# A change to a kernel

A Trainium2 kernel in raw Bass. Each change is traced through the code before it is run; then its result is given, and at the end why.

## The inputs

From the reference program:

~~~python
D_MODEL = 1024
BATCH = 1
SEQ = 512
DEPTH = 1
CHUNK = 64
EPS = 1e-6
A_HEADS = 8
A_KV_HEADS = 2
A_HEAD_DIM = 64
A_GROUP = A_HEADS // A_KV_HEADS
A_WINDOW = 128
A_WINDOW_CHUNKS = A_WINDOW // CHUNK
REL_BUCKETS = 32
REL_MAX_DIST = 128
B_HEADS = 4
B_KEY_DIM = 128
B_VAL_DIM = 128
B_CONV = 4
B_CONV_CH = 2 * B_HEADS * B_KEY_DIM + B_HEADS * B_VAL_DIM
MEM_LEN = 256
X_HEADS = 4
X_HEAD_DIM = 128
N_GROUPS = 4
EXPERTS_PER_GROUP = 8
N_EXPERTS = N_GROUPS * EXPERTS_PER_GROUP
TOP_K_IN_GROUP = 2
D_EXPERT = 256
IN_SIZES = (A_HEADS * A_HEAD_DIM, A_KV_HEADS * A_HEAD_DIM, A_KV_HEADS * A_HEAD_DIM,
            B_HEADS * B_KEY_DIM, B_HEADS * B_KEY_DIM, B_HEADS * B_VAL_DIM, B_HEADS * B_VAL_DIM,
            B_HEADS, B_HEADS, D_MODEL, D_MODEL)
IN_COLS = sum(IN_SIZES)
kernel_name = "hybrid_swa_gdn_hmoe_block"
~~~

The reference program's inputs, by name, type and shape:

~~~text
x: float32 [1, 512, 1024]
mem: float32 [1, 256, 1024]
rel_bias_table: float32 [32, 8]
norm_mix_g: float32 [1, 1024]
w_in: float32 [1, 1024, 4872]
a_sink: float32 [1, 8]
b_conv_w: float32 [1, 4, 1536]
b_A_log: float32 [1, 4]
b_dt_bias: float32 [1, 4]
b_norm_g: float32 [1, 128]
w_up_a: float32 [1, 512, 1024]
w_up_b: float32 [1, 512, 1024]
w_out: float32 [1, 1024, 1024]
norm_x_g: float32 [1, 1024]
norm_mem_g: float32 [1, 1024]
w_cq: float32 [1, 1024, 512]
w_ck: float32 [1, 1024, 512]
w_cv: float32 [1, 1024, 512]
w_co: float32 [1, 512, 1024]
norm_ffn_g: float32 [1, 1024]
w_group_router: float32 [1, 1024, 4]
b_group_router: float32 [1, 4]
w_expert_router: float32 [1, 1024, 32]
b_expert_router: float32 [1, 32]
w_exp_gate: float32 [1, 32, 1024, 256]
w_exp_up: float32 [1, 32, 1024, 256]
w_exp_down: float32 [1, 32, 256, 1024]
norm_final_g: float32 [1024]
~~~

## The kernel

This version passes the check below. Parts that the changes do not touch are left out, as marked.

~~~python
from contextlib import ExitStack
import numpy as np
import concourse.bass as bass
from concourse import mybir
F32 = mybir.dt.float32
I32 = mybir.dt.int32
ALU = mybir.AluOpType
ACT = mybir.ActivationFunctionType
AX = mybir.AxisListType.X
P = 128
T = 512
NT = T // P
D = 1024
KD = D // P
EPS = 1e-6
A_HEADS, A_DIM, WIN = 8, 64, 64
A_KEYS = 3 * WIN
BIAS_W = 192
B_HEADS = 4
X_HEADS = 4
MEM = 256
NM = MEM // P
BUCKETS = 32
EXPERTS, GROUPS, PER_GROUP, FE = 32, 4, 8, 256
CAP = 64
ROUNDS = T // CAP
ROUND_SLOTS = CAP * EXPERTS
SLOTS = T * EXPERTS
PAD_TOKEN = 1 << 20
LEVELS = [1, 2, 4, 8, 16, 32, 64]
BANKS = 8
RING = 3
CHUNK_W = 2048
UNROLL = 6
EARLY = 4
EW = 2 * KD * FE + 2 * D
TURNS, REST = divmod(EXPERTS, UNROLL)
DEEP = 3
BIG = 1e30
C_AQ, C_AK, C_BQ, C_BZ, C_AB, C_GA, C_GB = 0, 512, 768, 2304, 2816, 2824, 3848
K_ID, K_INCL, K_STRICT, K_ONES, K_M1T, K_LEVEL = 0, 1, 2, 3, 4, 5
K_COLS = (K_LEVEL + len(LEVELS)) * P
K_IOTA = K_COLS
K_BASE = K_IOTA + EXPERTS
K_GIOTA = K_BASE + EXPERTS
K_BUCKET = K_GIOTA + GROUPS
K_ALL = K_BUCKET + BIAS_W
# ... lines 48 to 73 left out
def job_order():
    jobs = [("vec",)] + [("hT", "mix", t, q) for t in range(NT) for q in range(2)]
# ... lines 76 to 84 left out
    def chunk_pair(a, b):
        out = []
        for kind in ("G", "kk", "qk", "tA", "tk", "tAT", "tv"):
            out += [(kind, a), (kind, b)]
        for n in range(1, len(LEVELS)):
            out += [("P", a, n), ("P", b, n)]
            for c in (a, b):
                if n < len(LEVELS) - 1:
                    out.append(("XP", c, n))
                out.append(("PX", c, n))
        out += [("w", a), ("w", b)]
        for c in (a, b):
            out.append(("u", c))
            if c:
                out.append(("o1", c))
            out.append(("o2", c))
            if c < NT - 1:
                out.append(("S", c))
        return out + [("ty", a), ("ty", b)]
    delta = chunk_pair(0, 1) + chunk_pair(2, 3)
    other = []
    gates = [("ga", f) for f in range(8)]
    for t in range(NT):
        other += [("sc", t, g) for g in range(4)] + gates[2 * t:2 * t + 1]
        other += [("pt", t, g) for g in range(4 if t else 2)] + gates[2 * t + 1:2 * t + 2] + [("pv", t)]
    n = 0
    for k, job in enumerate(delta):
        jobs.append(job)
        while n < len(other) and n * len(delta) < (k + 1) * len(other):
            jobs.append(other[n])
            n += 1
    jobs += [("gb", f) for f in range(8)]
    jobs += [("hT", "mem", t, q) for t in range(NM) for q in range(2)]
    jobs += [("ck", 0), ("ck", 1)]
    jobs += [(k, f) for f in range(8) for k in ("ua", "ub")]
    jobs += [("wo", q, tp) for q in range(4) for tp in range(2)]
    jobs += [("cv", 0), ("cv", 1)]
    jobs += [("hT", "x", t, q) for t in range(NT) for q in range(2)]
    jobs += [("cq", h) for h in range(X_HEADS)]
    jobs += [job for stage, t in [("xs", 0), ("xs", 1), ("xp", 0), ("xs", 2), ("xv", 0), ("xp", 1), ("xs", 3), ("xv", 1),
                                  ("xp", 2), ("co", 0), ("xv", 2), ("xp", 3), ("co", 1), ("xv", 3), ("co", 2)]
             for job in ([(stage, t)] if stage == "xv" else [(stage, t, 0), (stage, t, 1)])]
    ffn = [[("hT", "ffn", t, q) for q in range(2)] for t in range(NT)]
    jobs += ffn[0] + [("rt", 0), ("co", 3, 0)] + ffn[1] + [("co", 3, 1), ("rt", 1)] + ffn[2] + [("rt", 2)]
    jobs += ffn[3] + [("rt", 3), ("pos",)]
    return jobs
ON_ACT = {"tAT", "w", "u", "ty", "ga", "gb", "pt", "pv", "aq", "ak", "av", "ck", "cv", "cq", "xs", "xp", "xv"}
def emptied_by(job):
    return "act" if job[0] in ON_ACT or job[:2] == ("hT", "ffn") else "dve"
def chunks_of(job):
    k = job[0]
    if k == "conv":
        return [("w_in", C_BQ + 256 * (job[1] // 2))]
    if k == "z":
        return [("w_in", C_BZ + 256 * job[1])]
    if k == "aq":
        return [("w_in", C_AQ), ("w_in", C_AQ + 256)]
    if k in ("ak", "av"):
        return [("w_in", C_AK)]
    if k == "ga":
        return [("w_in", C_GA + 256 * (job[1] // 2))]
    if k == "gb":
        return [("w_in", C_GB + 256 * (job[1] // 2))]
    if k in ("ua", "ub"):
        return [(k, 512 * (job[1] // 4))]
    if k == "wo":
        return [("wo", 256 * job[1])]
    if k == "ck":
        return [("ck", 256 * job[1])]
    if k == "cv":
        return [("cv", 0), ("cv", 256)]
    if k == "cq":
        return [("cq", 256 * (job[1] // 2))]
    if k == "co":
        return [("co", 512 * job[2])]
    return []
def program(nc, x, mem, rel_bias_table, norm_mix_g, w_in, a_sink, b_conv_w, b_A_log, b_dt_bias, b_norm_g,
# ... lines 162 to 164 left out
    jobs = job_order()
    at = {job: n for n, job in enumerate(jobs)}
    nth = {}
    for who in ("act", "dve"):
        for n, job in enumerate(j for j in jobs if emptied_by(j) == who):
            nth[job] = n + 1
    chunks, last_use = [], {}
    for job in jobs:
        for c in chunks_of(job):
            if c not in last_use:
                chunks.append(c)
            last_use[c] = job
    place = {c: n for n, c in enumerate(chunks)}
    bias_rows = nc.dram_tensor("bias_rows", (A_HEADS, WIN, BIAS_W), F32, kind="Internal").ap()
    h_rows = nc.dram_tensor("h_rows", (T, D), F32, kind="Internal").ap()
    slot_token = nc.dram_tensor("slot_token", (SLOTS, 1), I32, kind="Internal").ap()
    y_rows = nc.dram_tensor("y_rows", (ROUND_SLOTS, D), F32, kind="Internal").ap()
    y_more = nc.dram_tensor("y_more", (SLOTS - ROUND_SLOTS, D), F32, kind="Internal").ap()
    with ExitStack() as ctx:
        def sb(name, shape, dt=F32):
            return ctx.enter_context(nc.sbuf_tensor(name, shape, dt))
        def sem(name):
            return ctx.enter_context(nc.semaphore(name))
        bank = ctx.enter_context(nc.psum_tensor("bank", [P, BANKS, 512], F32))
# ... lines 189 to 191 left out
        rows = sb("rows", [P, 2, D])
# ... lines 193 to 199 left out
        def cutter(buf, limit, start=0):
            top = [start]
            def cut(words, pattern=None, **kw):
                a = buf[:, top[0]:top[0] + words]
                top[0] += words
                assert top[0] <= limit, top[0]
                return a.rearrange(pattern, **kw) if pattern else a
            return cut
        cut = cutter(arena, arena_words)
# ... lines 209 to 211 left out
        zs = cut(NT * T, "p (i h d) -> p i h d", i=NT, h=B_HEADS)
# ... lines 213 to 216 left out
        av = cut(NT * P, "p (i t) -> p i t", i=NT)
        bias = cut(A_HEADS * A_KEYS, "p (h k) -> p h k", h=A_HEADS)
# ... lines 219 to 221 left out
        work = {}
        for name in ("e", "x", "a", "at", "xt", "bgk", "kd", "bv", "aqk", "w"):
            work[name] = cut(2 * T, "p (b h l) -> p b h l", b=2, h=B_HEADS)
        work["p"] = work["e"]
        u_sb = cut(T, "p (h l) -> p h l", h=B_HEADS)
        state = cut(T, "p (h l) -> p h l", h=B_HEADS)
        o_sb = cut(T, "p (h l) -> p h l", h=B_HEADS)
        o_sq = cut(T, "p (h l) -> p h l", h=B_HEADS)
        conv_y, conv_th, conv_sq = gate_a[:, 0:2, :], gate_a[:, 2:4, :], gate_a[:, 4:6, :]
        cut = cutter(arena, arena_words, EARLY * EW)
        ckT = cut(X_HEADS * MEM, "p (h m) -> p h m", h=X_HEADS)
        cv = cut(NM * X_HEADS * P, "p (m c) -> p m c", m=NM)
        cqT = cut(X_HEADS * T, "p (h t) -> p h t", h=X_HEADS)
        oxT = cqT
# ... lines 236 to 241 left out
        cut = cutter(hT[:, :, :].rearrange("p k t -> p (k t)"), KD * T)
# ... lines 243 to 249 left out
        cut = cutter(tiny, 768)
        cols = cut(3 * KD + 48)
        gcol = {k: cols[:, KD * n:KD * n + KD] for n, k in enumerate(("mix", "x", "mem"))}
        sink = cut(A_HEADS)
# ... lines 254 to 258 left out
        th16 = [cut(16) for _ in range(14)]
        (sp_m, sp_n, g_tok, beta, g_cum, g_last, gam, e_last, e_kd, s_bk, s_bgk, s_kd, s_bv, s_q) = th16
        rk16, neg_a, o_scale, one = cut(16), cut(B_HEADS), cut(16), cut(1)
        ss_qk = cut(32)
        stat = cut(32)
        cut = cutter(rt, 1280)
        w_rt = cut(KD * 36, "p (k c) -> p k c", k=KD)
        b_grp, b_exp = cut(GROUPS), cut(EXPERTS)
# ... lines 267 to 271 left out
        before = cut(160, "p (t e) -> p t e", t=NT + 1)
# ... lines 273 to 281 left out
        def const(k):
            return cst[:, k * P:(k + 1) * P]
        ident = const(K_ID)
        def over_heads(m):
            return m.rearrange("p (o l) -> p o l", o=1).to_broadcast([P, B_HEADS, P])
        def per_head(s, c, n=P):
            return s[:, 4 * c:4 * c + 4].rearrange("p (h o) -> p h o", o=1).to_broadcast([P, B_HEADS, n])
        x_in = [sem(f"x_in{t}") for t in range(NT)]
        first_in = sem("first_in")
        small_in = sem("small_in")
        mem_in = sem("mem_in")
# ... lines 293 to 306 left out
        zth_ready, z_ready, zs_ready = sem("zth_ready"), sem("z_ready"), sem("zs_ready")
# ... lines 308 to 314 left out
        x0_ready = sem("x0_ready")
        p_ready, inv_ready = sem("p_ready"), sem("inv_ready")
        aqk_ready, kside_ready, v_ready = sem("aqk_ready"), sem("kside_ready"), sem("v_ready")
        o1_ready, o_ready, y_ready, state_ready = sem("o1_ready"), sem("o_ready"), sem("y_ready"), sem("state_ready")
        sub_ready, p_exp, sum_ready, prob_ready = sem("sub_ready"), sem("p_exp"), sem("sum_ready"), sem("prob_ready")
        gbuf_free = sem("gbuf_free")
        xmax_ready, xexp, xprob_ready = sem("xmax_ready"), sem("xexp"), sem("xprob_ready")
# ... lines 322 to 325 left out
        oh_ready, slots_ready, w_exp_ready = sem("oh_ready"), sem("slots_ready"), sem("w_exp_ready")
# ... lines 327 to 342 left out
        step = {k: sem("step_" + k) for k in ("act", "dve", "pool")}
        def steps(eng, own):
            counted = {}
            def count(s):
                counted[s.name] = counted.get(s.name, 0) + 1
                return counted[s.name]
            def mark(ins, s=own):
                ins.then_inc(s, 1)
                count(s)
            def after(ins, s=own):
                ins.then_inc(s, 1)
                eng.wait_ge(s, count(s))
            def tell(s):
                eng.sem_inc(s, 1)
                count(s)
            return after, mark, tell, counted
        def job_done(eng, job):
            eng.wait_ge(done, at[job] + 1)
        def job_empty(eng, job):
            eng.wait_ge(emptied[emptied_by(job)], nth[job])
        def chunk(c):
            return ring[:, place[c] % RING, :]
        def bank_of(job):
            return bank[:, at[job] % BANKS, :]
        def zs_of(job):
            _, n, tp = job
            return zs[:, 2 * tp:2 * tp + 2, 2 * n:2 * n + 2, :].rearrange("p t h d -> p t (h d)")
        def scores_of(t):
            n = A_KEYS if t else P
            return score[:, 0:A_HEADS * n].rearrange("p (h k) -> p h k", h=A_HEADS)
        def per_a_head(i, n):
            return stat[:, 8 * i:8 * i + 8].rearrange("p (h o) -> p h o", o=1).to_broadcast([P, A_HEADS, n])
        NORM_TILES = {"mix": 0, "mem": NT, "x": NT + NM}
        HALF = P // 2
        def vector(v):
            return v.rearrange("(k p) -> k p", p=P)
        def everywhere(v, n):
            return v.to_broadcast([P, n])
# ... lines 381 to 395 left out
        FIRST, SMALL = 16 * len(first), 16 * len(small)
        def y_total(b):
            return 32 * (len(range(b, EXPERTS, DEEP)) + 1)
        MORE = (ROUNDS - 1) * EXPERTS
        def rounds(eng):
            with eng.Fori(1, ROUNDS, 1) as r:
                with eng.Fori(0, EXPERTS, 1) as e:
                    yield r, e, r * EXPERTS + e - EXPERTS
        block = ctx.enter_context(nc.Block())
        def chunk_source(c, lo):
            kind, c0 = c
            if kind == "ua":
                return w_up_a[0, 4 * lo:4 * lo + 256, c0:c0 + 512].rearrange("(k p) c -> p k c", p=HALF)
            w, width = {"w_in": (w_in, 256), "ub": (w_up_b, 512), "wo": (w_out, 256), "ck": (w_ck, 256),
                        "cv": (w_cv, 256), "cq": (w_cq, 256), "co": (w_co, 512)}[kind]
            return w[0, :, c0:c0 + width].rearrange("(k p) c -> p k c", p=P)[lo:lo + HALF]
        def expert_parts(b):
            w = arena[:, b * EW:(b + 1) * EW] if b < UNROLL - 1 else ring[:, :, :].rearrange("p r w -> p (r w)")
            return [w[:, 0:KD * FE].rearrange("p (k f) -> p k f", k=KD),
                    w[:, KD * FE:2 * KD * FE].rearrange("p (k f) -> p k f", k=KD),
                    w[:, 2 * KD * FE:EW].rearrange("p (k n) -> p k n", k=2)]
        def expert_sources(e):
            pick = bass.ds(e, 1) if not isinstance(e, int) else slice(e, e + 1)
            return [w_exp_gate[0, pick].rearrange("o (p k) f -> (o p) k f", k=KD),
                    w_exp_up[0, pick].rearrange("o (p k) f -> (o p) k f", k=KD),
                    w_exp_down[0, pick].rearrange("o (k p) n -> (o p) k n", p=P)]
        @block.sync
        def _(sp):
# ... lines 424 to 426 left out
            for n, c in enumerate(chunks):
# ... lines 428 to 435 left out
                if n == RING:
                    job_done(sp, ("hT", "mix", NT - 1, 1))
                    sp.dma_start(rows[:, :, :], mem[0].rearrange("(t p) d -> p t d", p=P)).then_inc(mem_in, 16)
                    sp.dma_start(slot_token.rearrange("(p n) o -> p (n o)", p=P), pad_list).then_inc(pad_out, 16)
                if n >= place[("wo", 768)]:
# ... lines 441 to 452 left out
            def load_part(b, i):
                sp.dma_start(expert_parts(b)[i], expert_sources(b)[i]).then_inc(w_loaded[b], 16)
            def write_row(t):
                sp.wait_ge(hrow_ready, t + 1)
                sp.dma_start(h_rows[t * P:(t + 1) * P, :], rows[:, t % 2, :]).then_inc(hrow_out[t % 2], 16)
            write_row(0)
            job_done(sp, ("xv", NT - 1))
# ... lines 460 to 476 left out
            def load_expert(i, b):
                parts, sources = expert_parts(b), expert_sources(i * UNROLL + b)
                sp.wait_ge(w_loaded[(b - 2) % UNROLL], i * 48 + (48 if b >= 2 else 0))
                sp.sem_inc(loading, 1)
                sp.wait_ge(gu_done, i * UNROLL + (b + 1 - UNROLL))
                for n in range(2):
                    sp.dma_start(parts[n], sources[n]).then_inc(w_loaded[b], 16)
                sp.wait_ge(down_done, i * UNROLL + (b + 1 - UNROLL))
                sp.dma_start(parts[2], sources[2]).then_inc(w_loaded[b], 16)
# ... lines 486 to 498 left out
            for t in range(NT):
                sp.wait_ge(fin_ready, t + 1)
                sp.dma_start(out[0, t * P:(t + 1) * P, :], rows[:, t % 2, :]).then_inc(out_done[t % 2], 16)
            for b in range(2):
                sp.wait_ge(out_done[b], 16 * NT // 2)
        @block.gpsimd
        def _(pool):
            after, _, _, _ = steps(pool, step["pool"])
            after(pool.memset(bias[:, :, :], -BIG), bias_clear)
            pool.wait_ge(small_in, SMALL)
            after(pool.tensor_scalar(gain_b, gain_b, 0.5, None, ALU.mult))
            for job in jobs:
                k, c = job[0], job[-1]
                if k == "z":
                    pool.wait_ge(z_ready, 2 * job[1] + c + 1)
                    z = zs[:, 2 * c:2 * c + 2, 2 * job[1]:2 * job[1] + 2, :]
                    gains = gain_b.rearrange("p (o l) -> p o l", o=1).to_broadcast([P, 2, P])
                    for t in range(2):
                        after(pool.tensor_tensor(z[:, t], z[:, t], gains, ALU.mult), zs_ready if t else step["pool"])
                if k == "G":
                    b = c % 2
# ... lines 520 to 524 left out
                if k == "tAT":
                    b = c % 2
                    pool.wait_ge(a_ready, c + 1)
                    after(pool.tensor_tensor(work["x"][:, b], work["a"][:, b], over_heads(const(K_LEVEL)), ALU.mult))
                    job_empty(pool, job)
                    after(pool.tensor_tensor(work["xt"][:, b], work["at"][:, b], over_heads(const(K_M1T)), ALU.mult), x0_ready)
                if k == "o2":
                    pool.wait_ge(o_ready, c + 1)
                    pool.wait_ge(zs_ready, 4)
                    after(pool.tensor_tensor(o_sb[:, :, :], o_sb[:, :, :], per_head(o_scale, c), ALU.mult))
                    after(pool.tensor_tensor(zs[:, c], zs[:, c], o_sb[:, :, :], ALU.mult), y_ready)
                if k == "sc" and c == 3:
                    t = job[1]
                    pool.wait_ge(sum_ready, t + 1)
                    s = scores_of(t)
                    after(pool.tensor_tensor(s, s, per_a_head(2, s.shape[2]), ALU.mult), prob_ready)
                if k == "xs" and c == 1:
                    pool.wait_ge(xmax_ready, 3 * (job[1] + 1))
                    pr = prob[job[1] % 2]
                    after(pool.tensor_tensor(pr, pr, per_head(stat, 3, MEM), ALU.mult), xprob_ready)
            job_done(pool, ("rt", NT - 1))
            after(pool.memset(xg, 0.0), xg_clear)
            pool.wait_ge(slots_ready, 2)
            pool.wait_ge(pad_out, 16)
            for j in range(2):
                for t in range(NT):
                    pool.indirect_dma_start(out=slot_token, out_offset=bass.IndirectOffsetOnAxis(ap=slot_i[j][:, t:t + 1], axis=0),
                                            in_=ids[:, t:t + 1], in_offset=None).then_inc(listed, 16)
            for b in range(2):
                pool.wait_ge(hrow_out[b], 16 * NT // 2)
# ... lines 555 to 557 left out
            def gather(i, count):
                for b in range(count):
                    if not isinstance(i, int) or i * UNROLL + b >= DEEP:
                        pool.wait_ge(turned, i * UNROLL + (b + 1 - DEEP))
                    col = idx_all[0:CAP, i * UNROLL + b:i * UNROLL + b + 1] if isinstance(i, int) else idx_all[0:CAP, bass.ds(i * UNROLL + b, 1)]
                    pool.tensor_copy(idx[b][0:CAP, :], col).then_inc(idx_set, 1)
                    pool.wait_ge(idx_set, i * UNROLL + b + 1)
                    pool.sem_inc(gathering, 1)
                    pool.indirect_dma_start(out=xg[:, b % DEEP, :], out_offset=None, in_=h_rows,
                                            in_offset=bass.IndirectOffsetOnAxis(ap=idx[b][0:CAP, :], axis=0),
                                            bounds_check=last_row, oob_is_err=False).then_inc(gathered[b], 16)
# ... lines 569 to 572 left out
            def pick(table, slots, bound, sems):
                for t in range(NT):
                    for j in range(2):
                        pool.indirect_dma_start(out=arena[:, (2 * t + j) * D:(2 * t + j + 1) * D], out_offset=None, in_=table,
                                                in_offset=bass.IndirectOffsetOnAxis(ap=slots[j][:, t:t + 1], axis=0),
                                                bounds_check=bound, oob_is_err=False).then_inc(sems[2 * t + j], 16)
# ... lines 579 to 596 left out
        def _(pe):
            def chunk_here(c):
                pe.wait_ge(chunk_in[place[c] % RING], 32 * (place[c] // RING + 1))
            def sums(o, pairs):
                for n, (l, r) in enumerate(pairs):
                    ins = pe.matmul(o, l, r, start=(n == 0), stop=(n == len(pairs) - 1))
                return ins
            def wide(c, k=KD):
                return chunk(c).rearrange("p (k c) -> p k c", k=k)
            def emit(job):
# ... lines 607 to 677 left out
                if k == "pt":
                    _, t, g = job
                    pe.wait_ge(prob_ready, t + 1)
                    s, own = scores_of(t), WIN if t else 0
                    for i in range(4):
# ... lines 683 to 698 left out
                if k in ("G", "kk", "qk", "tA", "tk", "tAT", "tv", "w", "u", "o1", "o2", "S", "ty", "P", "XP", "PX"):
# ... lines 700 to 712 left out
                    if k == "P" and job[2] == 1:
                        pe.wait_ge(x0_ready, c + 1)
                    if k == "P" and job[2] > 1:
                        job_empty(pe, ("PX", c, job[2] - 1))
                    if k in ("XP", "PX"):
                        job_empty(pe, ("P", c, job[2]))
                    if k == "u" and c:
                        job_empty(pe, ("w", c))
                    if k in ("o2", "S"):
                        job_empty(pe, ("u", c))
                    for h in range(B_HEADS):
                        pairs = {
                            "G": lambda: [(g_tok[:, 4 * c + h:4 * c + h + 1].to_broadcast([P, P]), const(K_INCL))],
# ... lines 726 to 813 left out
            def turn(b, s):
                pe.sem_inc(turning, 1)
                for kk in range(KD):
                    src = xg[:, b % DEEP, :].rearrange("p (d k) -> p k d", k=KD)[:, kk, :]
                    ins = pe.transpose(bank[:, 0, CAP * kk:CAP * kk + CAP], src, ident[0:CAP, 0:CAP])
                ins.then_inc(s, 1)
            def turn_rows(i, b):
                pe.wait_ge(gathered[b], 16 * i + 16)
                turn(b, turned)
            def gate_up(b, x, s):
                gate, up, _ = expert_parts(b)
                for kk in range(KD):
                    for half in range(2):
                        for n, w in enumerate((gate, up)):
                            ins = pe.matmul(bank[CAP * half:CAP * half + CAP, 1, P * n:P * n + P], xgT[:, x, kk, :],
                                            w[:, kk, P * half:P * half + P], start=(kk == 0 and n == 0), stop=(kk == KD - 1),
                                            skip_group_check=True)
                ins.then_inc(s, 1)
            def down_rows(b, o, s):
                down = expert_parts(b)[2]
                for kk in range(2):
                    for half in range(2):
                        ins = pe.matmul(bank[CAP * half:CAP * half + CAP, o, :], hidT[:, CAP * kk:CAP * kk + CAP],
                                        down[:, kk, 512 * half:512 * half + 512], start=(kk == 0), stop=(kk == 1))
                ins.then_inc(s, 1)
            def expert(i, b, turn_next):
                e1 = i * UNROLL + b + 1
                pe.wait_ge(w_loaded[b], 48 * i + 48)
                pe.wait_ge(turned_sb, e1)
                gate_up(b, b % 2, gu_done)
                turn_next()
                pe.wait_ge(hid_ready, e1)
                pe.transpose(bank[:, 2, 0:P], hid, ident).then_inc(hidT_done, 1)
                pe.wait_ge(hidT_ready, e1)
                pe.wait_ge(y_sb, e1)
                down_rows(b, 4 + b % 2, down_done)
# ... lines 850 to 871 left out
        def _(act):
            after, _, _, _ = steps(act, step["act"])
            def copy(o, i, s, scale=1.0):
                after(nc.scalar.activation(o, i, ACT.Copy, scale=scale), s)
            for dst, src in first:
                act.dma_start(dst, src).then_inc(first_in, 16)
            def norm_rows(phase, tiles, source):
                base = NORM_TILES[phase]
                for t in range(tiles):
                    junk = rows[:, t % 2, :] if phase != "mem" else score[:, 0:D]
                    if phase == "mix":
                        act.wait_ge(x_in[t], 16)
                    after(nc.scalar.activation(junk, source(t), ACT.Square, accum_out=squares[:, base + t:base + t + 1]), squared)
                act.wait_ge(rstd_ready, {"mix": 1, "mem": 2, "x": 3}[phase])
                for t in range(tiles):
                    if t >= 2:
                        job_done(act, ("hT", phase, t - 2, 1))
                    after(nc.scalar.activation(rows[:, t % 2, :], source(t), ACT.Copy, scale=rstd[:, base + t:base + t + 1]), rows_ready)
            norm_rows("mix", NT, lambda t: xres[:, t, :])
            for n, job in enumerate(jobs):
# ... lines 892 to 895 left out
                if mine:
                    job_done(act, job)
                e = emptied["act"]
                if k == "bias":
                    act.wait_ge(biasf_ready, 1)
                    act.dma_start(bias_rows, bias_f[0:A_HEADS, :].rearrange("p (o c) -> p o c", o=1).to_broadcast([A_HEADS, WIN, BIAS_W])).then_inc(bias_out, 16)
                    act.wait_ge(bias_out, 16)
                    act.wait_ge(bias_clear, 1)
                    for lo in (0, WIN):
                        src = bass.AP(tensor=bias_rows.tensor, offset=bias_rows.offset + WIN - 1,
                                      ap=[[BIAS_W - 1, WIN], [WIN * BIAS_W, A_HEADS], [1, 2 * WIN]])
                        act.dma_start(bias[lo:lo + WIN, :, lo:lo + 2 * WIN], src).then_inc(bias_in, 16)
                if k == "conv":
                    act.wait_ge(conv_ready, c + 1)
# ... lines 910 to 939 left out
                if k in ("ga", "gb"):
                    if k == "ga" and c == 0:
                        act.wait_ge(silu_ready, 12)
                        job_done(act, ("ss", 7))
                    after(nc.scalar.activation((gate_a if k == "ga" else gate_b)[:, c, :], o, ACT.Tanh, scale=0.5), e)
                if k == "sc" and c == 3:
                    s = scores_of(job[1])
                    act.wait_ge(sub_ready, job[1] + 1)
                    after(nc.scalar.activation(stat[:, 8:16], stat[:, 8:16], ACT.Exp))
                    after(nc.scalar.activation(s, s, ACT.Exp), p_exp)
                if k == "pt":
                    g = c
                    if g < 2:
# ... lines 953 to 965 left out
                    copy(u_sb[:, :, :], oh4, e)
                if k == "ty":
                    copy(ybT[:, :, c * P:(c + 1) * P], oh4, e)
                    if c == NT - 1:
                        act.wait_ge(mem_in, 16)
                        norm_rows("mem", NM, lambda t: rows[:, t, :])
                if k == "ck":
                    copy(ckT[:, 2 * c:2 * c + 2, :], o.rearrange("p (h m) -> p h m", h=2), e)
                if k == "cv":
                    copy(cv[:, c, :], o, e)
                if k == "wo" and job[1:] == (3, 1):
                    act.wait_ge(res_ready, 1)
# ... lines 978 to 1016 left out
            def act_experts(i, count):
                for b in range(count):
                    e1, y = i * UNROLL + b + 1, b % DEEP
                    act.wait_ge(gu_done, e1)
                    nc.scalar.activation(gate_th, bank[:, 1, 0:P], ACT.Tanh, scale=0.5).then_inc(gth_ready, 1)
                    act.wait_ge(down_done, e1)
                    act.wait_ge(y_out[y], i * (32 * UNROLL // DEEP) + 32 * (b // DEEP) + 32)
                    nc.scalar.activation(ysb[:, y, :], bank[:, 4 + b % 2, :], ACT.Copy).then_inc(y_sb, 1)
                    act.wait_ge(y_sb, e1 + 2)
                    for half in range(2):
                        dst = y_rows.rearrange("(s e) n -> s e n", e=EXPERTS)[0:CAP, bass.ds(i * UNROLL + b, 1), 512 * half:512 * half + 512]
                        act.dma_start(dst.rearrange("s o n -> s (o n)"), ysb[CAP * half:CAP * half + CAP, y, :]).then_inc(y_out[y], 16)
# ... lines 1029 to 1057 left out
        def _(dve):
            after, mark, tell, counted = steps(dve, step["dve"])
            tt, ts, stt = nc.vector.tensor_tensor, nc.vector.tensor_scalar, nc.vector.scalar_tensor_tensor
            e = emptied["dve"]
            def rsqrt(o, v, n, s=None):
                tmp = newton[:, 0:n]
                after(ts(o.bitcast(I32), v.bitcast(I32), 1, None, ALU.arith_shift_right))
                after(ts(o.bitcast(I32), o.bitcast(I32), -1.0, 1597463007.0, ALU.mult, ALU.add))
                for i in range(3):
                    after(tt(tmp, o, o, ALU.mult))
                    after(stt(out=tmp, in0=tmp, scalar=-0.5, in1=v, op0=ALU.mult, op1=ALU.mult))
                    after(stt(out=o, in0=tmp, scalar=1.5, in1=o, op0=ALU.add, op1=ALU.mult), (s if i == 2 else None) or step["dve"])
            def rms(base, n, s=None):
                dve.wait_ge(squared, base + n)
                after(ts(var[:, 0:n], squares[:, base:base + n], 1.0 / D, EPS, ALU.mult, ALU.add))
                rsqrt(rstd[:, base:base + n], var[:, 0:n], n, s)
            after(nc.vector.memset(one, 1.0))
            rms(0, NT, rstd_ready)
            def tap(i, s):
                n = 3 * KD + 12 * (3 - s) + i
                return cols[:, n:n + 1]
            def silu(i):
                dve.wait_ge(th_ready, i + 1)
                after(stt(out=qkv[:, i, :], in0=conv_th[:, i % 2, :], scalar=1.0, in1=conv_y[:, i % 2, :], op0=ALU.add, op1=ALU.mult), silu_ready)
            for job in jobs:
                k, o, c = job[0], bank_of(job), job[-1]
                oh4 = o.rearrange("p (h l) -> p h l", h=4)
                mine = emptied_by(job) == "dve"
                if mine:
                    job_done(dve, job)
                if k == "vec":
                    after(nc.vector.tensor_copy(cols, o[:, 0:3 * KD + 48]), e)
# ... lines 1090 to 1150 left out
                if k == "sc":
# ... lines 1152 to 1159 left out
                    if g == 3:
                        dve.wait_ge(e, nth[job])
                        after(nc.vector.tensor_reduce(stat[:, 0:8], s, AX, ALU.max))
                        after(tt(stat[:, 0:8], stat[:, 0:8], sink, ALU.max))
                        after(tt(stat[:, 8:16], sink, stat[:, 0:8], ALU.subtract))
                        after(tt(s, s, per_a_head(0, n), ALU.subtract), sub_ready)
                        dve.wait_ge(p_exp, t + 1)
                        after(nc.vector.tensor_reduce(stat[:, 0:8], s, AX, ALU.add))
                        after(tt(stat[:, 0:8], stat[:, 0:8], stat[:, 8:16], ALU.add))
                        after(nc.vector.reciprocal(stat[:, 16:24], stat[:, 0:8]), sum_ready)
                if k == "G":
                    b = c % 2
                    dve.wait_ge(coef_ready, 1)
                    for h in range(B_HEADS):
                        ins = ts(work["e"][:, b, h], oh4[:, h], g_cum[:, 4 * c + h:4 * c + h + 1], 0.0, ALU.subtract, ALU.min)
                        mark(ins) if h < 3 else after(ins, diff_ready)
# ... lines 1176 to 1195 left out
                if k in ("P", "XP", "PX"):
# ... lines 1197 to 1199 left out
                    else:
                        w = work["x" if k == "XP" else "xt"][:, b]
                        after(tt(w, w, oh4, ALU.subtract), e)
                if k == "o1":
                    if c:
                        dve.wait_ge(y_ready, c)
                    after(tt(o_sb[:, :, :], oh4, per_head(gam, c), ALU.mult), o1_ready)
                    tell(e)
                if k == "o2":
                    if c == 0:
                        after(nc.vector.tensor_copy(o_sb[:, :, :], oh4))
                    else:
                        after(tt(o_sb[:, :, :], o_sb[:, :, :], oh4, ALU.add))
                    after(tt(o_sq[:, :, :], o_sb[:, :, :], o_sb[:, :, :], ALU.mult))
                    tell(e)
                    sq = s_q[:, 4 * c:4 * c + 4]
                    after(nc.vector.tensor_reduce(stat[:, 24:28], o_sq[:, :, :], AX, ALU.add))
                    after(tt(stat[:, 24:28], stat[:, 24:28], sq, ALU.mult))
                    after(tt(stat[:, 24:28], stat[:, 24:28], sq, ALU.mult))
                    after(ts(stat[:, 24:28], stat[:, 24:28], 1.0 / P, EPS, ALU.mult, ALU.add))
                    rsqrt(stat[:, 28:32], stat[:, 24:28], 4)
                    after(tt(o_scale[:, 4 * c:4 * c + 4], stat[:, 28:32], sq, ALU.mult), o_ready)
                if k == "S":
                    if c == 0:
                        after(nc.vector.tensor_copy(state[:, :, :], oh4), state_ready)
                    else:
                        after(tt(state[:, :, :], state[:, :, :], per_head(e_last, c), ALU.mult))
# ... lines 1227 to 1239 left out
                if k == "wo":
# ... lines 1241 to 1243 left out
                    if (q, tp) == (3, 1):
                        dve.wait_ge(e, nth[job])
                        tell(res_ready)
                        rms(NORM_TILES["x"], NT, rstd_ready)
                if k == "gb" and c == 0:
                    rms(NORM_TILES["mem"], NM, rstd_ready)
                if k == "xs":
                    _, t, hp = job
                    job_done(dve, job)
                    nm = stat[:, 4 + 2 * hp:6 + 2 * hp]
                    after(nc.vector.tensor_reduce(stat[:, 0:2], o.rearrange("p (h m) -> p h m", h=2), AX, ALU.max))
# ... lines 1255 to 1280 left out
                    def first_max(o1h, values, n, iota, m, tmp):
                        after(nc.vector.tensor_reduce(m, values, AX, ALU.max))
                        after(tt(o1h, values, bc(m, n), ALU.is_equal))
                        after(tt(o1h, o1h, along(iota, n), ALU.mult))
                        after(nc.vector.tensor_reduce(tmp, o1h, AX, ALU.max))
                        after(tt(o1h, o1h, bc(tmp, n), ALU.is_equal))
# ... lines 1287 to 1321 left out
            def dve_experts(i, count):
                for b in range(count):
                    e1 = i * UNROLL + b + 1
                    dve.wait_ge(turned, e1)
                    nc.vector.tensor_copy(xgT[:, b % 2, :, :], bank[:, 0, :].rearrange("p (k s) -> p k s", k=KD)).then_inc(turned_sb, 1)
                    dve.wait_ge(gth_ready, e1)
                    nc.vector.scalar_tensor_tensor(out=gated, in0=gate_th, scalar=1.0, in1=bank[:, 1, 0:P], op0=ALU.add, op1=ALU.mult).then_inc(step["dve"], 1)
                    dve.wait_ge(step["dve"], e1 + counted[step["dve"].name])
                    nc.vector.scalar_tensor_tensor(out=hid, in0=gated, scalar=0.5, in1=bank[:, 1, P:2 * P], op0=ALU.mult, op1=ALU.mult).then_inc(hid_ready, 1)
                    dve.wait_ge(hidT_done, e1)
                    nc.vector.tensor_copy(hidT, bank[:, 2, 0:P]).then_inc(hidT_ready, 1)
# ... lines 1333 to 1357 left out
_INS = ['x', 'mem', 'rel_bias_table', 'norm_mix_g', 'w_in', 'a_sink', 'b_conv_w', 'b_A_log', 'b_dt_bias', 'b_norm_g', 'w_up_a', 'w_up_b', 'w_out', 'norm_x_g', 'norm_mem_g', 'w_cq', 'w_ck', 'w_cv', 'w_co', 'norm_ffn_g', 'w_group_router', 'b_group_router', 'w_expert_router', 'b_expert_router', 'w_exp_gate', 'w_exp_up', 'w_exp_down', 'norm_final_g']
def kernel(**inputs):
# ... lines 1360 to 1365 left out
    for name, a in named:
        arrays[f"in_{name}"] = a
        args.append(nc.dram_tensor(f"in_{name}", a.shape, mybir.dt.from_np(a.dtype), kind="ExternalInput").ap())
    args.append(nc.dram_tensor("result", (1, T, D), F32, kind="ExternalOutput").ap())
# ... lines 1370 to 1373 left out
~~~

## The check

Each version is built for the chip and then run in the instruction-level simulator with its race detector on. The run must end, and the outputs must be finite and agree with the reference within bounds. A version can fail by a data race, a semaphore race, a deadlock, NaN or inf, wrong values, a read of memory that it has not written, or a refusal by the build. The simulator fills memory that was never written with NaN and refuses most reads of bytes that still belong to an earlier tile. The race detector takes semaphore waits and drains, with what follows from them, as order. Queue order serves between TensorE's matmuls and transposes, except in the row-tile case below; on another engine it does not order a compute instruction's write after an earlier compute instruction's read, whatever the distance. It also counts as data races, when nothing orders them, two engines on one PSUM bank and 32-partition quadrant, reads included; two matmuls from different row tiles of one tiling mode into one bank and quadrant; and two Pool instructions in which different Q7 cores both read or both write the same 16 partitions, the cores being counted from each operand's start partition. A wait on an engine's compute instruction covers its earlier compute instructions. Most reads of SBUF or PSUM bytes last written under another tensor's name are refused, padding included.

## Change 1, to the kernel above

~~~diff
--- before.py
+++ after.py
@@ -92,16 +92,13 @@
                 if n < len(LEVELS) - 1:
                     out.append(("XP", c, n))
                 out.append(("PX", c, n))
-        out += [("w", a), ("w", b)]
+        out += [("w", c) for c in (a, b) if c]
         for c in (a, b):
-            out.append(("u", c))
-            if c:
-                out.append(("o1", c))
-            out.append(("o2", c))
-            if c < NT - 1:
-                out.append(("S", c))
-        return out + [("ty", a), ("ty", b)]
+            out += [("u", c)] + [("o1", c)] * (c > 0) + [("S", c)] * (c < NT - 1) + [("o2", c)]
+        return out
     delta = chunk_pair(0, 1) + chunk_pair(2, 3)
+    delta.insert(delta.index(("tv", 3)) + 1, ("ty", 0))
+    delta.insert(delta.index(("ty", 0)) + 1, ("ty", 1))
     other = []
     gates = [("ga", f) for f in range(8)]
     for t in range(NT):
@@ -113,7 +110,7 @@
         while n < len(other) and n * len(delta) < (k + 1) * len(other):
             jobs.append(other[n])
             n += 1
-    jobs += [("gb", f) for f in range(8)]
+    jobs += [("gb", f) for f in range(3)] + [("ty", 2), ("ty", 3)] + [("gb", f) for f in range(3, 8)]
     jobs += [("hT", "mem", t, q) for t in range(NM) for q in range(2)]
     jobs += [("ck", 0), ("ck", 1)]
     jobs += [(k, f) for f in range(8) for k in ("ua", "ub")]
@@ -128,7 +125,8 @@
     jobs += ffn[0] + [("rt", 0), ("co", 3, 0)] + ffn[1] + [("co", 3, 1), ("rt", 1)] + ffn[2] + [("rt", 2)]
     jobs += ffn[3] + [("rt", 3), ("pos",)]
     return jobs
-ON_ACT = {"tAT", "w", "u", "ty", "ga", "gb", "pt", "pv", "aq", "ak", "av", "ck", "cv", "cq", "xs", "xp", "xv"}
+LEAD = 4
+ON_ACT = {"o2", "tAT", "w", "u", "ty", "ga", "gb", "pt", "pv", "aq", "ak", "av", "ck", "cv", "cq", "xs", "xp", "xv"}
 def emptied_by(job):
     return "act" if job[0] in ON_ACT or job[:2] == ("hT", "ffn") else "dve"
 def chunks_of(job):
@@ -168,6 +166,8 @@
     for who in ("act", "dve"):
         for n, job in enumerate(j for j in jobs if emptied_by(j) == who):
             nth[job] = n + 1
+    softmax_at = {jobs[at[("pt", t, 0)] - LEAD]: t for t in range(NT)}
+    norm_at = {jobs[at[("ty", c)] - LEAD]: c for c in (0, 2)}
     chunks, last_use = [], {}
     for job in jobs:
         for c in chunks_of(job):
@@ -225,8 +225,7 @@
         work["p"] = work["e"]
         u_sb = cut(T, "p (h l) -> p h l", h=B_HEADS)
         state = cut(T, "p (h l) -> p h l", h=B_HEADS)
-        o_sb = cut(T, "p (h l) -> p h l", h=B_HEADS)
-        o_sq = cut(T, "p (h l) -> p h l", h=B_HEADS)
+        o_sb = cut(2 * T, "p (b h l) -> p b h l", b=2, h=B_HEADS)
         conv_y, conv_th, conv_sq = gate_a[:, 0:2, :], gate_a[:, 2:4, :], gate_a[:, 4:6, :]
         cut = cutter(arena, arena_words, EARLY * EW)
         ckT = cut(X_HEADS * MEM, "p (h m) -> p h m", h=X_HEADS)
@@ -260,7 +259,7 @@
         (sp_m, sp_n, g_tok, beta, g_cum, g_last, gam, e_last, e_kd, s_bk, s_bgk, s_kd, s_bv, s_q) = th16
         rk16, neg_a, o_scale, one = cut(16), cut(B_HEADS), cut(16), cut(1)
         ss_qk = cut(32)
-        stat = cut(32)
+        stat, sums8, o_stat = cut(32), cut(A_HEADS), cut(16)
         cut = cutter(rt, 1280)
         w_rt = cut(KD * 36, "p (k c) -> p k c", k=KD)
         b_grp, b_exp = cut(GROUPS), cut(EXPERTS)
@@ -315,7 +314,7 @@
         x0_ready = sem("x0_ready")
         p_ready, inv_ready = sem("p_ready"), sem("inv_ready")
         aqk_ready, kside_ready, v_ready = sem("aqk_ready"), sem("kside_ready"), sem("v_ready")
-        o1_ready, o_ready, y_ready, state_ready = sem("o1_ready"), sem("o_ready"), sem("y_ready"), sem("state_ready")
+        o1_ready, o_raw, o_ready, y_ready, state_ready = sem("o1_ready"), sem("o_raw"), sem("o_ready"), sem("y_ready"), sem("state_ready")
         sub_ready, p_exp, sum_ready, prob_ready = sem("sub_ready"), sem("p_exp"), sem("sum_ready"), sem("prob_ready")
         gbuf_free = sem("gbuf_free")
         xmax_ready, xexp, xprob_ready = sem("xmax_ready"), sem("xexp"), sem("xprob_ready")
@@ -509,6 +508,18 @@
             after(pool.tensor_scalar(gain_b, gain_b, 0.5, None, ALU.mult))
             for job in jobs:
                 k, c = job[0], job[-1]
+                if job in norm_at:
+                    pool.wait_ge(o_ready, norm_at[job] // 2 + 1)
+                    pool.wait_ge(zs_ready, 4)
+                    for ch in (norm_at[job], norm_at[job] + 1):
+                        o_c = o_sb[:, ch % 2]
+                        after(pool.tensor_tensor(o_c, o_c, per_head(o_scale, ch), ALU.mult))
+                        after(pool.tensor_tensor(zs[:, ch], zs[:, ch], o_c, ALU.mult), y_ready)
+                if job in softmax_at:
+                    t = softmax_at[job]
+                    pool.wait_ge(sum_ready, t + 1)
+                    s = scores_of(t)
+                    after(pool.tensor_tensor(s, s, per_a_head(2, s.shape[2]), ALU.mult), prob_ready)
                 if k == "z":
                     pool.wait_ge(z_ready, 2 * job[1] + c + 1)
                     z = zs[:, 2 * c:2 * c + 2, 2 * job[1]:2 * job[1] + 2, :]
@@ -528,25 +539,15 @@
                     after(pool.tensor_tensor(work["x"][:, b], work["a"][:, b], over_heads(const(K_LEVEL)), ALU.mult))
                     job_empty(pool, job)
                     after(pool.tensor_tensor(work["xt"][:, b], work["at"][:, b], over_heads(const(K_M1T)), ALU.mult), x0_ready)
-                if k == "o2":
-                    pool.wait_ge(o_ready, c + 1)
-                    pool.wait_ge(zs_ready, 4)
-                    after(pool.tensor_tensor(o_sb[:, :, :], o_sb[:, :, :], per_head(o_scale, c), ALU.mult))
-                    after(pool.tensor_tensor(zs[:, c], zs[:, c], o_sb[:, :, :], ALU.mult), y_ready)
-                if k == "sc" and c == 3:
-                    t = job[1]
-                    pool.wait_ge(sum_ready, t + 1)
-                    s = scores_of(t)
-                    after(pool.tensor_tensor(s, s, per_a_head(2, s.shape[2]), ALU.mult), prob_ready)
                 if k == "xs" and c == 1:
                     pool.wait_ge(xmax_ready, 3 * (job[1] + 1))
                     pr = prob[job[1] % 2]
                     after(pool.tensor_tensor(pr, pr, per_head(stat, 3, MEM), ALU.mult), xprob_ready)
             job_done(pool, ("rt", NT - 1))
             after(pool.memset(xg, 0.0), xg_clear)
-            pool.wait_ge(slots_ready, 2)
             pool.wait_ge(pad_out, 16)
             for j in range(2):
+                pool.wait_ge(slots_ready, j + 1)
                 for t in range(NT):
                     pool.indirect_dma_start(out=slot_token, out_offset=bass.IndirectOffsetOnAxis(ap=slot_i[j][:, t:t + 1], axis=0),
                                             in_=ids[:, t:t + 1], in_offset=None).then_inc(listed, 16)
@@ -716,6 +717,8 @@
                         job_empty(pe, ("PX", c, job[2] - 1))
                     if k in ("XP", "PX"):
                         job_empty(pe, ("P", c, job[2]))
+                    if k == "o1" and c >= 2:
+                        pe.wait_ge(state_ready, c)
                     if k == "u" and c:
                         job_empty(pe, ("w", c))
                     if k in ("o2", "S"):
@@ -896,6 +899,13 @@
                 if mine:
                     job_done(act, job)
                 e = emptied["act"]
+                if k == "o2":
+                    act.wait_ge(o_raw, c + 1)
+                    if c == 2:
+                        act.wait_ge(o_ready, 1)
+                    for h in range(B_HEADS):
+                        n = 4 * (c % 2) + h
+                        after(nc.scalar.activation(oh4[:, h], o_sb[:, c % 2, h], ACT.Square, accum_out=o_stat[:, n:n + 1]), e if h == 3 else step["act"])
                 if k == "bias":
                     act.wait_ge(biasf_ready, 1)
                     act.dma_start(bias_rows, bias_f[0:A_HEADS, :].rearrange("p (o c) -> p o c", o=1).to_broadcast([A_HEADS, WIN, BIAS_W])).then_inc(bias_out, 16)
@@ -945,8 +955,9 @@
                 if k == "sc" and c == 3:
                     s = scores_of(job[1])
                     act.wait_ge(sub_ready, job[1] + 1)
-                    after(nc.scalar.activation(stat[:, 8:16], stat[:, 8:16], ACT.Exp))
-                    after(nc.scalar.activation(s, s, ACT.Exp), p_exp)
+                    for h in range(A_HEADS):
+                        after(nc.scalar.activation(s[:, h], s[:, h], ACT.Exp, bias=stat[:, 8 + h:9 + h], accum_out=sums8[:, h:h + 1]))
+                    after(nc.scalar.activation(stat[:, 0:8], stat[:, 0:8], ACT.Exp), p_exp)
                 if k == "pt":
                     g = c
                     if g < 2:
@@ -966,9 +977,10 @@
                     copy(u_sb[:, :, :], oh4, e)
                 if k == "ty":
                     copy(ybT[:, :, c * P:(c + 1) * P], oh4, e)
-                    if c == NT - 1:
-                        act.wait_ge(mem_in, 16)
-                        norm_rows("mem", NM, lambda t: rows[:, t, :])
+                if job == ("gb", 0):
+                    act.wait_ge(mem_in, 16)
+                    job_done(act, ("pt", NT - 1, 3))
+                    norm_rows("mem", NM, lambda t: rows[:, t, :])
                 if k == "ck":
                     copy(ckT[:, 2 * c:2 * c + 2, :], o.rearrange("p (h m) -> p h m", h=2), e)
                 if k == "cv":
@@ -1083,6 +1095,19 @@
                 k, o, c = job[0], bank_of(job), job[-1]
                 oh4 = o.rearrange("p (h l) -> p h l", h=4)
                 mine = emptied_by(job) == "dve"
+                if job in norm_at:
+                    ch = norm_at[job]
+                    job_empty(dve, ("o2", ch + 1))
+                    sq = s_q[:, 4 * ch:4 * ch + 8]
+                    after(tt(o_stat[:, 0:8], o_stat[:, 0:8], sq, ALU.mult))
+                    after(tt(o_stat[:, 0:8], o_stat[:, 0:8], sq, ALU.mult))
+                    after(ts(o_stat[:, 0:8], o_stat[:, 0:8], 1.0 / P, EPS, ALU.mult, ALU.add))
+                    rsqrt(o_stat[:, 8:16], o_stat[:, 0:8], 8)
+                    after(tt(o_scale[:, 4 * ch:4 * ch + 8], o_stat[:, 8:16], sq, ALU.mult), o_ready)
+                if job in softmax_at:
+                    dve.wait_ge(p_exp, softmax_at[job] + 1)
+                    after(tt(stat[:, 0:8], stat[:, 0:8], sums8, ALU.add))
+                    after(nc.vector.reciprocal(stat[:, 16:24], stat[:, 0:8]), sum_ready)
                 if mine:
                     job_done(dve, job)
                 if k == "vec":
@@ -1161,12 +1186,8 @@
                         dve.wait_ge(e, nth[job])
                         after(nc.vector.tensor_reduce(stat[:, 0:8], s, AX, ALU.max))
                         after(tt(stat[:, 0:8], stat[:, 0:8], sink, ALU.max))
-                        after(tt(stat[:, 8:16], sink, stat[:, 0:8], ALU.subtract))
-                        after(tt(s, s, per_a_head(0, n), ALU.subtract), sub_ready)
-                        dve.wait_ge(p_exp, t + 1)
-                        after(nc.vector.tensor_reduce(stat[:, 0:8], s, AX, ALU.add))
-                        after(tt(stat[:, 0:8], stat[:, 0:8], stat[:, 8:16], ALU.add))
-                        after(nc.vector.reciprocal(stat[:, 16:24], stat[:, 0:8]), sum_ready)
+                        after(ts(stat[:, 8:16], stat[:, 0:8], -1.0, None, ALU.mult))
+                        after(tt(stat[:, 0:8], sink, stat[:, 0:8], ALU.subtract), sub_ready)
                 if k == "G":
                     b = c % 2
                     dve.wait_ge(coef_ready, 1)
@@ -1201,24 +1222,16 @@
                         w = work["x" if k == "XP" else "xt"][:, b]
                         after(tt(w, w, oh4, ALU.subtract), e)
                 if k == "o1":
-                    if c:
-                        dve.wait_ge(y_ready, c)
-                    after(tt(o_sb[:, :, :], oh4, per_head(gam, c), ALU.mult), o1_ready)
+                    if c >= 2:
+                        dve.wait_ge(y_ready, c - 1)
+                    after(tt(o_sb[:, c % 2], oh4, per_head(gam, c), ALU.mult), o1_ready)
                     tell(e)
                 if k == "o2":
+                    job_done(dve, job)
                     if c == 0:
-                        after(nc.vector.tensor_copy(o_sb[:, :, :], oh4))
+                        after(nc.vector.tensor_copy(o_sb[:, 0], oh4), o_raw)
                     else:
-                        after(tt(o_sb[:, :, :], o_sb[:, :, :], oh4, ALU.add))
-                    after(tt(o_sq[:, :, :], o_sb[:, :, :], o_sb[:, :, :], ALU.mult))
-                    tell(e)
-                    sq = s_q[:, 4 * c:4 * c + 4]
-                    after(nc.vector.tensor_reduce(stat[:, 24:28], o_sq[:, :, :], AX, ALU.add))
-                    after(tt(stat[:, 24:28], stat[:, 24:28], sq, ALU.mult))
-                    after(tt(stat[:, 24:28], stat[:, 24:28], sq, ALU.mult))
-                    after(ts(stat[:, 24:28], stat[:, 24:28], 1.0 / P, EPS, ALU.mult, ALU.add))
-                    rsqrt(stat[:, 28:32], stat[:, 24:28], 4)
-                    after(tt(o_scale[:, 4 * c:4 * c + 4], stat[:, 28:32], sq, ALU.mult), o_ready)
+                        after(tt(o_sb[:, c % 2], o_sb[:, c % 2], oh4, ALU.add), o_raw)
                 if k == "S":
                     if c == 0:
                         after(nc.vector.tensor_copy(state[:, :, :], oh4), state_ready)
@@ -1245,7 +1258,7 @@
                         dve.wait_ge(e, nth[job])
                         tell(res_ready)
                         rms(NORM_TILES["x"], NT, rstd_ready)
-                if k == "gb" and c == 0:
+                if k == "gb" and c == 1:
                     rms(NORM_TILES["mem"], NM, rstd_ready)
                 if k == "xs":
                     _, t, hp = job
~~~

### Trace

1. The diff, in order.
 - `chunk_pair`: `("w", 0)` goes; each chunk becomes u, o1, S, o2; ty leaves the pair. ty 0 and ty 1 are inserted after `("tv", 3)`.
 - ty 2 and ty 3 are placed after `("gb", 2)`.
 - `LEAD = 4`; "o2" joins `ON_ACT`; new maps `softmax_at` and `norm_at`.
 - `o_sb` gets two halves and `o_sq` goes; `tiny` gains `sums8` (8) and `o_stat` (16); new semaphore `o_raw`.
 - Pool: the norm and softmax multiplies move to the mapped jobs; `slots_ready` is waited per j.
 - PE: o1 with c >= 2 waits `state_ready`.
 - ACT: new o2 body (Square into PSUM, `accum_out` into `o_stat`); exp per head with bias and sum; the mem norm moves to gb 0.
 - DVE: norm and softmax tail at the mapped jobs; sc, o1 and o2 bodies change; the mem rms moves to gb 1.

2. Removed `("w", 0)`. Does u 0 lose a wait? u 0 reads the inverse of chunk 0. `("w", 1)` still stands before u 0, and TensorE issues in order. The per-kind waits (lines 700 to 712) are left out. If w 1 waits for chunk 1's last PX, that count on DVE comes after chunk 0's. `job_empty(pe, ("w", c))` is asked only `if k == "u" and c`, so no lookup of a missing job is printed.

3. State order. S(c) now precedes o2(c). DVE overwrites `state` only after S(c)'s matmul is done, and u(c) and o1(c) were issued before it; matmuls complete in program order. For o1 2 the new wait wants `state_ready` 2, given by S 0 and S 1; o1 3 wants 3, given by S 2. Satisfiable. o2(c) does not read the state, as far as the printed waits show.

4. o2 bank. DVE reads it and signals `o_raw`; ACT waits `o_raw, c + 1`, then writes Square output as fp32 into the same bank and increments `emptied["act"]` once, at h == 3. The Trainium skill's PSUM page lets ScalarE write PSUM in 4-byte dtypes, and the wait keeps the two engines apart. DVE's old `tell(e)` is gone, matching `nth`, which now counts o2 under "act". Counts agree.

5. `o_sb` reuse. o1 2 waits `y_ready` 1, given by Pool after chunk 0's product; o1 3 waits 2. ACT's Square reads of chunks 0 and 1 precede `o_ready` 1, since DVE's norm waits `("o2", 1)` empty. Half 0 is free when rewritten.

6. `o_stat` reuse. ACT writes columns 0 to 3 for c = 2 after `act.wait_ge(o_ready, 1)`, so DVE's use for pair 0 is over. Closed by that line.

7. Where do the mapped jobs fall? Lengths first.
 - `other`: t = 0 gives 4 + 1 + 2 + 1 + 1 = 9, the other three give 11 each; total 42.
 - `delta`: each pair has 14 front jobs and 5·6 + 4 = 34 level jobs. Pair (0,1) adds 1 w and 7, so 56. Pair (2,3) adds 2 w and 7, so 57. With two ty: 115.
 - `("tv", 3)` is delta index 56 + 13 = 69, so ty 0 is 70. o2 1 is index 55. Four job places before ty 0 lies well after o2 1, so the first norm is placed after its producers.

8. Softmax places. Between `("sc", t, 3)` and `("pt", t, 0)` stands one gate, and each step in `other` spans two or three delta jobs (115/42 = 2.74). So the distance is at least 2 + 1 + 2 + 1 = 6, and four before pt is after sc 3. DVE's wait on `p_exp` therefore follows its own `sub_ready` increment. ACT reaches sc 3 in its own order. This holds for every t.

9. Second norm place. The last `other` job has n = 41 and goes in once 41·115 < (k+1)·42, that is k + 1 = 113, after delta index 112 (u 3). Index 113 is o1 3 and index 114, the last, is o2 3. Nothing is appended after it. Then come gb 0, gb 1, gb 2, ty 2. So `at[("ty", 2)] - 4` steps over gb 2, gb 1 and gb 0 and lands on `("o2", 3)`. Hence `norm_at[("o2", 3)] == 2`.

10. Is that early for DVE? At job `("o2", 3)` the DVE loop first meets `if job in norm_at:`, which stands before `if mine:` and before `if k == "o2":`. With ch = 2 it runs `job_empty(dve, ("o2", ch + 1))`, a wait for `emptied["act"]` to reach `nth[("o2", 3)]`.
 That count comes from ACT's o2 body for c = 3, which begins with `act.wait_ge(o_raw, 4)`. The increments of `o_raw` are DVE's `after(..., o_raw)`, one per o2: o2 0, 1 and 2 make 3. The fourth is in `if k == "o2":` of this same iteration, behind the wait.
 DVE waits for ACT and ACT for DVE.

11. Could another route lift either count? ACT raises `emptied["act"]` once per job in order, and `after` waits each one out, so later jobs cannot fill in; ACT is held at o2 3. No other printed line raises `o_raw`. Pool at the same job waits `o_ready` 2, which comes later still in DVE's block. The left-out head of `job_order` only adds jobs in front and cannot shift a difference of four at the tail.

12. Does the pair (0, 1) escape? Yes: its norm job lies past o2 1 (step 7), so the stall is met only at the end of the delta stage.

13. Remaining places.
 - Exp with bias: `stat[:, 8:16]` holds minus the maximum, written before `sub_ready`; `sums8` is written by ACT before `p_exp` and read by DVE after it. The [P, 1] bias is legal.
 - A next sc 3 on DVE overwrites `stat[:, 0:8]` after the same engine's waited softmax tail.
 - Mem norm: ACT issues it at gb 0 with `job_done(act, ("pt", NT - 1, 3))`, an earlier job; DVE's rms is at gb 1. DVE empties no job between that needs it, so no cycle, though the stall is already reached.
 - `slots_ready`, j + 1: j = 1 still wants 2.
 - `tiny` grows by 24 words against 768; some cuts are left out, so no total can be formed.

14. Weighing. One fault, certain on every schedule: at `("o2", 3)` DVE waits for ACT's emptying, which needs the `o_raw` increment DVE issues afterwards. No data race or bad operand was found ahead of it. The forecast is a deadlock.

Verdict before the run: it deadlocks (chance of passing: 3 in 100).

### Result

The version deadlocked.

~~~text
DeadlockException: Deadlock detected!
simulate(): machine quiescent with 33 timeline(s) still parked — deadlock:
  core 0 I-126: parked on SemWait { wait: SyncWait { sync_type: semaphore, id: 111, ant_name: Some("done"), wait_mode: sem_ge_imm, wait_value: Some(205), wait_reg: None }, receive_overhead_ns: 0 }
  core 0 I-2200: parked on SemWait { wait: SyncWait { sync_type: semaphore, id: 151, ant_name: Some("y_ready"), wait_mode: sem_ge_imm, wait_value: Some(3), wait_reg: None }, receive_overhead_ns: 29 }
  core 0 I-3919: parked on SemWait { wait: SyncWait { sync_type: semaphore, id: 149, ant_name: Some("o_raw"), wait_mode: sem_ge_imm, wait_value: Some(4), wait_reg: None }, receive_overhead_ns: 8 }
[cut]
~~~

## Trying a fix

Step 10 found it: `o_raw` parked at 4 is ACT's wait for chunk 3, while DVE's fourth increment stands behind its norm block. `y_ready` 3, likely TensorE's ty 2, follows; `done` 205 belongs to another line. The message is cut. The pair 2 norm must follow `("o2", 3)`.

~~~diff
--- before.py
+++ after.py
@@ -168,5 +168,5 @@
             nth[job] = n + 1
     softmax_at = {jobs[at[("pt", t, 0)] - LEAD]: t for t in range(NT)}
-    norm_at = {jobs[at[("ty", c)] - LEAD]: c for c in (0, 2)}
+    norm_at = {jobs[at[("ty", c)] - LEAD + c // 2]: c for c in (0, 2)}
     chunks, last_use = [], {}
     for job in jobs:
~~~

The second norm moves to `("gb", 0)`, one job after `("o2", 3)`, so DVE issues the fourth `o_raw` before it waits for ACT. The first norm and the job order stay as they were. ACT's mem norm at gb 0 then waits for DVE's rms at gb 1; DVE's norm needs only the earlier o2 3 emptying, so no cycle. The remaining risk is a fault hidden after this point, in left-out aliases or in the split `slots_ready` wait. Chance of passing: 80 in 100.

The patched version passed the check.

The patched version passed, so the ring of waits is gone and the check found no second fault behind it; it was not run on a chip. The patch cures the fault: the second norm now starts at `("gb", 0)`, three places before ty 2 instead of four, and that place of lead is all it gives up. The first norm and the softmax places are as the change set them. `slots_ready` and the mem norm passed within the whole, not alone.

## Why change 1 failed

The rule is in the code: an engine may not wait for a count that depends on its own later instruction. Before the change DVE computed the norm inside its own o2 body, after writing `o_sb`, and emptied o2 itself. The norm's own waits were for DVE's earlier instructions, so they could not close a ring. A chip would hang as well, since the debugging page of the Trainium skill names an unsatisfiable set of semaphore waits as a cause of hangs.

The trace in hindsight. The forecast was right, by the real cause. Steps 9 and 10 decided it: the first places the second norm on `("o2", 3)`, the second follows the DVE and ACT waits in a circle.

Step 2 rested on left-out lines for the kind waits, and step 13 could form no `tiny` total because some cuts are left out. The failing run bears out step 12, since ACT had passed its `o_raw` waits for the first three chunks. The new o2, softmax and state code of steps 3 to 6 and 8 stays in the patched version, which passes with only the second norm's place moved.

To carry over. When work is hoisted a fixed number of places ahead in a job list shared by all engines, find the job it lands on and check that no count it waits for depends, directly or through other engines, on an instruction that the same engine issues later. A count from another engine's later job is allowed if it does not: ACT's mem norm at gb 0 waits for DVE's rms at gb 1.
